# Layer-0 MoE combine feeding the layer-1 QKV phase: expert-output sum moved to an accumulating DMA, gate rows kept resident, load/normalise pipeline reordered

A Trainium2 kernel in Tile, reviewed for correctness before it was run.

## The reference

~~~python
import math
import jax, jax.numpy as jnp
from jax import lax
import numpy as np
D_MODEL = 1024
BATCH = 1
SEQ = 1024
DEPTH = 2
GRID_W = 64
CTX_LEN = 256
N_MIXERS = 2
EPS = 1e-6
D_RNN = 1024
RG_BLOCKS = 8
RG_BLOCK = D_RNN // RG_BLOCKS
CONV_W = 4
CONV_LEFT = 2
RG_C = 8.0
DA_HEADS = 8
DA_HEAD_DIM = D_MODEL // DA_HEADS // 2
ROPE_THETA = 10000.0
Q_BLOCK = 128
N_EXPERTS = 32
N_GROUPS = 4
EXPERTS_PER_GROUP = N_EXPERTS // N_GROUPS
TOP_K = 2
D_EXPERT = 512
MOE_BLOCK = 128
kernel_name = 'hybrid_rglru_diffattn_groupmoe_block'
def rms_norm(x, g):
    xf = x.astype(jnp.float32)
    y = xf * lax.rsqrt(jnp.mean(xf * xf, axis=-1, keepdims=True) + EPS)
    return y.astype(x.dtype) * g
def modulate(h, shift, scale):
    return h * (1.0 + scale) + shift
def adaln_chunks(cond, w_mod, b_mod):
    return jnp.split(jax.nn.silu(cond) @ w_mod + b_mod, 6, axis=-1)
def centred_dwconv(x, w, b):
    T = x.shape[1]
    xp = jnp.pad(x, ((0, 0), (CONV_LEFT, CONV_W - 1 - CONV_LEFT), (0, 0)))
    y = xp[:, 0:T] * w[0]
    for k in range(1, CONV_W):
        y = y + xp[:, k:k + T] * w[k]
    return y + b
def rglru_coeffs(u, wa, ba, wi, bi, lam):
    B_, T, _ = u.shape
    ur = u.reshape(B_, T, RG_BLOCKS, RG_BLOCK)
    r = jax.nn.sigmoid(jnp.einsum('btnk,nkj->btnj', ur, wa).reshape(B_, T, D_RNN) + ba)
    i = jax.nn.sigmoid(jnp.einsum('btnk,nkj->btnj', ur, wi).reshape(B_, T, D_RNN) + bi)
    log_a = -RG_C * r.astype(jnp.float32) * jax.nn.softplus(-lam.astype(jnp.float32))
    a = jnp.exp(log_a)
    b = jnp.sqrt(-jnp.expm1(2.0 * log_a)) * (i * u).astype(jnp.float32)
    return a, b
def _combine(left, right):
    a1, b1 = left
    a2, b2 = right
    return a1 * a2, a2 * b1 + b2
def linear_scan(a, b, h0, reverse):
    A, H = lax.associative_scan(_combine, (a, b), axis=1, reverse=reverse)
    if h0 is None:
        return H
    return H + A * h0[:, None, :]
def rglru_mixer(hx, hc, w_in, conv_w, conv_b, ga_w, ga_b, gx_w, gx_b, lam, w_out, need_ctx):
    def branches(h):
        y, u = jnp.split(h @ w_in, 2, axis=-1)
        return jax.nn.gelu(y), centred_dwconv(u, conv_w, conv_b)
    yx, ux = branches(hx)
    yc, uc = branches(hc)
    hs_x = None
    hs_c = None
    for d in range(2):
        rev = d == 1
        a_c, b_c = rglru_coeffs(uc, ga_w[d], ga_b[d], gx_w[d], gx_b[d], lam[d])
        h_c = linear_scan(a_c, b_c, None, rev)
        h0 = h_c[:, 0] if rev else h_c[:, -1]
        a_x, b_x = rglru_coeffs(ux, ga_w[d], ga_b[d], gx_w[d], gx_b[d], lam[d])
        h_x = linear_scan(a_x, b_x, h0, rev)
        hs_x = h_x if hs_x is None else hs_x + h_x
        hs_c = h_c if hs_c is None else hs_c + h_c
    out_x = (hs_x.astype(hx.dtype) * yx) @ w_out
    out_c = (hs_c.astype(hc.dtype) * yc) @ w_out if need_ctx else None
    return out_x, out_c
def rope_tables(n_tokens):
    n_rows = n_tokens // GRID_W
    row = jnp.repeat(jnp.arange(n_rows), GRID_W).astype(jnp.float32)
    col = jnp.tile(jnp.arange(GRID_W), n_rows).astype(jnp.float32)
    n_freq = DA_HEAD_DIM // 4
    inv = 1.0 / (ROPE_THETA ** (jnp.arange(n_freq, dtype=jnp.float32) / n_freq))
    ang = jnp.stack([row, col], axis=-1)[:, :, None] * inv
    ang = jnp.broadcast_to(ang[:, :, None, :], (n_tokens, 2, 2, n_freq)).reshape(n_tokens, DA_HEAD_DIM)
    return jnp.cos(ang), jnp.sin(ang)
def apply_rope(x, cos, sin):
    xr = x.reshape(x.shape[:-1] + (2, 2, DA_HEAD_DIM // 4))
    rot = jnp.concatenate([-xr[..., 1:2, :], xr[..., 0:1, :]], axis=-2).reshape(x.shape)
    c = cos[:, None, None, :].astype(x.dtype)
    s = sin[:, None, None, :].astype(x.dtype)
    return x * c + rot * s
def diff_softmax_attend(q, k, v, lam, subln_g, lambda_init):
    s = jnp.einsum('bhiqd,bhikd->bhiqk', q, k).astype(jnp.float32)
    p = jax.nn.softmax(s, axis=-1)
    w = p[:, :, 0] - lam * p[:, :, 1]
    o = jnp.einsum('bhqk,bhkv->bhqv', w.astype(v.dtype), v)
    return rms_norm(o, subln_g) * (1.0 - lambda_init)
def diff_attn_mixer(hx, hc, w_qkv, lam_vecs, subln_g, w_o, lambda_init, need_ctx):
    B_, S, _ = hx.shape
    C = hc.shape[1]
    def project(h):
        T = h.shape[1]
        q, k, v = jnp.split(h @ w_qkv, 3, axis=-1)
        return (q.reshape(B_, T, DA_HEADS, 2, DA_HEAD_DIM),
                k.reshape(B_, T, DA_HEADS, 2, DA_HEAD_DIM),
                v.reshape(B_, T, DA_HEADS, 2 * DA_HEAD_DIM))
    qx, kx, vx = project(hx)
    qc, kc, vc = project(hc)
    cos, sin = rope_tables(S)
    qx = apply_rope(qx, cos, sin)
    kx = apply_rope(kx, cos, sin)
    scale = DA_HEAD_DIM ** -0.5
    qk_heads = lambda t: jnp.transpose(t, (0, 2, 3, 1, 4))
    v_heads = lambda t: jnp.transpose(t, (0, 2, 1, 3))
    lf = lam_vecs.astype(jnp.float32)
    lam = jnp.exp(jnp.sum(lf[0] * lf[1])) - jnp.exp(jnp.sum(lf[2] * lf[3])) + lambda_init
    kc_h = qk_heads(kc)
    vc_h = v_heads(vc)
    k_all = jnp.concatenate([qk_heads(kx), kc_h], axis=3)
    v_all = jnp.concatenate([v_heads(vx), vc_h], axis=2)
    qx_h = qk_heads(qx) * scale
    nb = S // Q_BLOCK
    q_blocks = jnp.moveaxis(qx_h.reshape(B_, DA_HEADS, 2, nb, Q_BLOCK, DA_HEAD_DIM), 3, 0)
    o = lax.map(lambda qb: diff_softmax_attend(qb, k_all, v_all, lam, subln_g, lambda_init), q_blocks)
    o = jnp.transpose(o, (1, 0, 3, 2, 4)).reshape(B_, S, D_MODEL)
    out_x = o @ w_o
    out_c = None
    if need_ctx:
        oc = diff_softmax_attend(qk_heads(qc) * scale, kc_h, vc_h, lam, subln_g, lambda_init)
        out_c = jnp.transpose(oc, (0, 2, 1, 3)).reshape(B_, C, D_MODEL) @ w_o
    return out_x, out_c
def moe_ffn(h, router_w, router_bias, w_gate, w_up, w_down):
    N, D = h.shape
    s = jax.nn.sigmoid((h @ router_w).astype(jnp.float32))
    s_sel = s + router_bias.astype(jnp.float32)
    grp_score = lax.top_k(s_sel.reshape(N, N_GROUPS, EXPERTS_PER_GROUP), 2)[0].sum(-1)
    grp = jnp.argmax(grp_score, axis=-1)
    in_grp = (jnp.arange(N_EXPERTS) // EXPERTS_PER_GROUP)[None, :] == grp[:, None]
    _, idx = lax.top_k(jnp.where(in_grp, s_sel, -jnp.inf), TOP_K)
    wts = jnp.take_along_axis(s, idx, axis=-1)
    wts = wts / jnp.sum(wts, axis=-1, keepdims=True)
    e_flat = idx.reshape(-1)
    t_flat = jnp.repeat(jnp.arange(N), TOP_K)
    w_flat = wts.reshape(-1)
    order = jnp.argsort(e_flat)
    e_s, t_s, w_s = e_flat[order], t_flat[order], w_flat[order]
    counts = jnp.bincount(e_flat, length=N_EXPERTS)
    starts = jnp.cumsum(counts) - counts
    padded = ((counts + MOE_BLOCK - 1) // MOE_BLOCK) * MOE_BLOCK
    p_ends = jnp.cumsum(padded)
    p_starts = p_ends - padded
    dest = p_starts[e_s] + jnp.arange(N * TOP_K) - starts[e_s]
    n_blocks = -(-(N * TOP_K) // MOE_BLOCK) + N_EXPERTS
    P = n_blocks * MOE_BLOCK
    buf_tok = jnp.zeros((P,), jnp.int32).at[dest].set(t_s.astype(jnp.int32))
    buf_w = jnp.zeros((P,), jnp.float32).at[dest].set(w_s)
    blk_exp = jnp.minimum(jnp.searchsorted(p_ends, jnp.arange(n_blocks) * MOE_BLOCK, side='right'), N_EXPERTS - 1)
    xb = h[buf_tok].reshape(n_blocks, MOE_BLOCK, D)
    def expert_block(args):
        xblk, e = args
        return (jax.nn.silu(xblk @ w_gate[e]) * (xblk @ w_up[e])) @ w_down[e]
    yb = lax.map(expert_block, (xb, blk_exp)).reshape(P, D)
    return jnp.zeros_like(h).at[buf_tok].add(yb * buf_w[:, None].astype(yb.dtype))
def setup_inputs(seed: int = 0) -> dict:
    key = jax.random.key(seed)
    ks = iter(jax.random.split(key, 40))
    f32 = jnp.float32
    nrm = lambda shape, sc: jax.random.normal(next(ks), shape, f32) * sc
    n_rg = (DEPTH + N_MIXERS - 1) // N_MIXERS
    n_da = DEPTH // N_MIXERS
    D = D_MODEL
    a8 = jax.random.uniform(next(ks), (n_rg, 2, D_RNN), f32, 0.9, 0.999)
    p = a8 ** (1.0 / RG_C)
    rg_lambda = jnp.log(p) - jnp.log1p(-p)
    return {
        'x': nrm((BATCH, SEQ, D), 1.0),
        'c': nrm((BATCH, D), 1.0),
        'ctx': nrm((BATCH, CTX_LEN, D), 1.0),
        'c_ctx': nrm((D,), 1.0),
        'w_mod': nrm((DEPTH, D, 6 * D), 0.5 * D ** -0.5),
        'b_mod': nrm((DEPTH, 6 * D), 0.02),
        'norm1_g': 1.0 + nrm((DEPTH, D), 0.05),
        'norm2_g': 1.0 + nrm((DEPTH, D), 0.05),
        'rg_w_in': nrm((n_rg, D, 2 * D_RNN), D ** -0.5),
        'rg_conv_w': nrm((n_rg, CONV_W, D_RNN), CONV_W ** -0.5),
        'rg_conv_b': nrm((n_rg, D_RNN), 0.02),
        'rg_gate_a_w': nrm((n_rg, 2, RG_BLOCKS, RG_BLOCK, RG_BLOCK), RG_BLOCK ** -0.5),
        'rg_gate_a_b': nrm((n_rg, 2, D_RNN), 0.02),
        'rg_gate_x_w': nrm((n_rg, 2, RG_BLOCKS, RG_BLOCK, RG_BLOCK), RG_BLOCK ** -0.5),
        'rg_gate_x_b': nrm((n_rg, 2, D_RNN), 0.02),
        'rg_lambda': rg_lambda,
        'rg_w_out': nrm((n_rg, D_RNN, D), D_RNN ** -0.5),
        'da_w_qkv': nrm((n_da, D, 3 * D), D ** -0.5),
        'da_lambda': nrm((n_da, 4, DA_HEAD_DIM), 0.1),
        'da_subln_g': 1.0 + nrm((n_da, 2 * DA_HEAD_DIM), 0.05),
        'da_w_o': nrm((n_da, D, D), D ** -0.5),
        'router_w': nrm((D, N_EXPERTS), D ** -0.5),
        'router_bias': nrm((N_EXPERTS,), 0.01),
        'moe_w_gate': nrm((DEPTH, N_EXPERTS, D, D_EXPERT), D ** -0.5),
        'moe_w_up': nrm((DEPTH, N_EXPERTS, D, D_EXPERT), D ** -0.5),
        'moe_w_down': nrm((DEPTH, N_EXPERTS, D_EXPERT, D), D_EXPERT ** -0.5),
        'final_g': 1.0 + nrm((D,), 0.05),
    }
def reference(x, c, ctx, c_ctx, w_mod, b_mod, norm1_g, norm2_g, rg_w_in, rg_conv_w, rg_conv_b,
              rg_gate_a_w, rg_gate_a_b, rg_gate_x_w, rg_gate_x_b, rg_lambda, rg_w_out,
              da_w_qkv, da_lambda, da_subln_g, da_w_o, router_w, router_bias,
              moe_w_gate, moe_w_up, moe_w_down, final_g):
    B_, S, D = x.shape
    C = ctx.shape[1]
    cond_x = c[:, None, :]
    cond_c = c_ctx[None, None, :]
    i_rg = 0
    i_da = 0
    for layer in range(DEPTH):
        need_ctx = layer < DEPTH - 1
        shx1, scx1, gx1, shx2, scx2, gx2 = adaln_chunks(cond_x, w_mod[layer], b_mod[layer])
        shc1, scc1, gc1, shc2, scc2, gc2 = adaln_chunks(cond_c, w_mod[layer], b_mod[layer])
        hx = modulate(rms_norm(x, norm1_g[layer]), shx1, scx1)
        hc = modulate(rms_norm(ctx, norm1_g[layer]), shc1, scc1)
        if layer % N_MIXERS == 0:
            ox, oc = rglru_mixer(hx, hc, rg_w_in[i_rg], rg_conv_w[i_rg], rg_conv_b[i_rg],
                                 rg_gate_a_w[i_rg], rg_gate_a_b[i_rg], rg_gate_x_w[i_rg],
                                 rg_gate_x_b[i_rg], rg_lambda[i_rg], rg_w_out[i_rg], need_ctx)
            i_rg += 1
        else:
            lambda_init = 0.8 - 0.6 * math.exp(-0.3 * layer)
            ox, oc = diff_attn_mixer(hx, hc, da_w_qkv[i_da], da_lambda[i_da], da_subln_g[i_da],
                                     da_w_o[i_da], lambda_init, need_ctx)
            i_da += 1
        x = x + gx1 * ox
        hx2 = modulate(rms_norm(x, norm2_g[layer]), shx2, scx2)
        if need_ctx:
            ctx = ctx + gc1 * oc
            hc2 = modulate(rms_norm(ctx, norm2_g[layer]), shc2, scc2)
            tokens = jnp.concatenate([hx2.reshape(-1, D), hc2.reshape(-1, D)], axis=0)
            y = moe_ffn(tokens, router_w, router_bias, moe_w_gate[layer], moe_w_up[layer], moe_w_down[layer])
            x = x + gx2 * y[:B_ * S].reshape(B_, S, D)
            ctx = ctx + gc2 * y[B_ * S:].reshape(B_, C, D)
        else:
            y = moe_ffn(hx2.reshape(-1, D), router_w, router_bias, moe_w_gate[layer], moe_w_up[layer], moe_w_down[layer])
            x = x + gx2 * y.reshape(B_, S, D)
    return rms_norm(x, final_g)
_drawn_inputs = setup_inputs
def setup_inputs(seed=0):
    import zlib
    import numpy as np
    out = dict(_drawn_inputs(seed))
    spreads = {}
    factors = {'rg_gate_a_b': 6.961, 'rg_gate_x_b': 4.724, 'da_subln_g': 4.146}
    for name, (base, spread) in spreads.items():
        noise = np.random.default_rng([zlib.crc32(name.encode()), seed]).standard_normal(out[name].shape)
        drawn = base * np.exp(spread * noise) if base else spread * noise
        out[name] = __import__('jax').numpy.asarray(drawn.astype(out[name].dtype))
    for name, factor in factors.items():
        out[name] = (out[name] * factor).astype(out[name].dtype)
    return out
~~~

## The kernel before

This version passed the check below.

Parts that the change does not touch are left out, as marked.

~~~python
import math
from contextlib import ExitStack
import numpy as np
import concourse.bass as bass
import concourse.tile as tile
from concourse import mybir
from concourse._compat import with_exitstack
from concourse.masks import make_identity
F32 = mybir.dt.float32
F32R = mybir.dt.float32r
I32 = mybir.dt.int32
AF = mybir.ActivationFunctionType
OP = mybir.AluOpType
AX = mybir.AxisListType
PSUM = bass.MemoryType.PSUM
DRAM = bass.MemoryType.DRAM
P = 128
D = 1024
KD = D // P
S = 1024
C = 256
T = S + C
E = 32
F = 512
KF = F // P
NB = 8
UL = 2 + C + 2 + S + 1
UO = UL - 3
XO = C + 2
EPS = 1e-6
BIG = 1.0e30
HEADS = 8
HD = 64
LAMBDA_INIT = 0.8 - 0.6 * math.exp(-0.3)
XT = S // P
TT = T // P
OOB = 1 << 20
FIRST = [0, 2, 1, 3, 4, 5]
ORDER = [g * 8 + i for i in range(8) for g in range(4)]
NR = 6
NM = 20
B = P // 2
# ... lines 43 to 51 left out
def model(ctx, tc, A, out):
    nc = tc.nc
    ctx.enter_context(tc.manual_schedule())
    def pool(name, bufs=1, side=None, space=None):
# ... lines 56 to 60 left out
        return tc.alloc_tile_pool(name=name, bufs=bufs, reuse_waits="tile" if space is not DRAM else "pool", **kw)
    dram = pool("dram", space=DRAM)
    modd = [dram.tile([2, 6 * D], F32, name=f"modd{l}") for l in range(2)]
    hsyd = dram.tile([D - 2 * P, T], F32, name="hsyd")
    xd = dram.tile([T, D], F32, name="xd")
    xe = dram.tile([S, D], F32, name="xe")
    od = dram.tile([S, D], F32, name="od")
    h2d = [dram.tile([T, D], F32, name="h2d0"), dram.tile([S, D], F32, name="h2d1")]
    yd = [dram.tile([2 * T, D], F32, name="yd0"), dram.tile([2 * S, D], F32, name="yd1")]
    slotd = [dram.tile([E * T, 3], I32, name="slotd0"), dram.tile([E * S, 3], I32, name="slotd1")]
    const = pool("const")
    ident = const.tile([P, P], F32, name="ident")
    make_identity(nc, ident)
    side = const.tile([P, 1], F32, name="side")
    nc.vector.memset(side[:B], 0.0)
    nc.vector.memset(side[B:], 1.0)
    ones = const.tile([P, P], F32, name="ones")
    nc.gpsimd.memset(ones, 1.0)
    spacer = const.tile([1, 1], F32, name="spacer")
    ie = const.tile([P, E], F32, name="ie")
    nc.gpsimd.iota(ie.bitcast(I32), pattern=[[1, E]], base=0, channel_multiplier=0)
    nc.vector.tensor_scalar(ie, ie.bitcast(I32), 1.0 / 64.0, None, op0=OP.mult)
    nblk = const.tile([P, E], I32, name="nblk")
    wide = [const.tile([P, UO], F32, name=f"wide{i}") for i in range(3)]
    htp = pool("ht", side="right")
    hth = htp.tile([P, KD, T], F32R, name="hth")
    htl = htp.tile([P, KD, T], F32R, name="htl")
    modp = pool("modp")
    vec = modp.tile([P, 104], F32, name="vec")
    crg = modp.tile([P, 16], F32, name="crg")
    crn = modp.tile([P, 16], F32, name="crn")
    cs = modp.tile([P, KD, 32], F32, name="cs")
# ... lines 93 to 97 left out
    crow = pb.tile([16, P], F32, name="crow")
    nc.sync.dma_start(crow[0:8, :], A["c"].rearrange("o (j p) -> (o j) p", p=P))
    nc.sync.dma_start(crow[8:16, :], A["c_ctx"].rearrange("(j p) -> j p", p=P))
    vrow = pb.tile([104, P], F32, name="vrow")
# ... lines 102 to 108 left out
    def mod_load(l, r, j, eng):
        res = []
        for h in range(2):
            wm = modp.tile([P, 1024], F32, name="wm", bufs=5)
            c0 = r * 2048 + h * 1024
            eng.dma_start(wm, A["w_mod"][l].rearrange("(j p) n -> p j n", p=P)[:, j, c0:c0 + 1024])
            res.append(wm)
        return res
    bmod = modp.tile([P, 512], F32, name="bmod")
    nc.vector.memset(bmod, 0.0)
    def mod_bias(l, r, eng):
        for v in range(2):
            eng.dma_start(bmod[v:P:32, :], A["b_mod"][l, r * 2048:(r + 1) * 2048].rearrange("(g n) -> g n", g=4))
    def mod_mm(ps, wm, j):
        for g in range(4):
            nc.tensor.matmul(ps[32 * g:32 * g + 32, :], cs[:, j, :], wm[g // 2][:, (g % 2) * 512:(g % 2 + 1) * 512],
                             start=(j == 0), stop=(j == KD - 1), tile_position=(0, 32 * g))
    def mod_out(l, r, ps):
        mt = modp.tile([P, 512], F32, name="mt", tag="wm", bufs=5)
# ... lines 128 to 131 left out
    mcol = [pl.tile([P, 2, 16], F32, name=f"mcol{l}") for l, pl in enumerate((modp, const))]
# ... lines 133 to 140 left out
    def mod_steps(rounds, pspool, tag, eng, beng, rest, ctag):
        todo = []
        for l, r in rounds:
            nxt = mod_load(l, r, 0, eng)
            for step in todo:
                step()
# ... lines 147 to 150 left out
            ps = pspool.tile([P, 512], F32, name="mps", tag=tag, bufs=1)
            for j in range(KD):
                cur = nxt
                if j + 1 < KD:
                    nxt = mod_load(l, r, j + 1, eng)
                mod_mm(ps, cur, j)
                if j + 1 < KD:
                    yield
            todo = [lambda l=l, r=r, ps=ps: mod_out(l, r, ps)]
            if r == 0:
                mt = mod_out(l, r, ps)
                def cols(l=l, mt=mt):
                    ps = pspool.tile([P, 512], F32, name="cps", tag=ctag[0], bufs=ctag[1])
# ... lines 164 to 168 left out
    def rsqrt_start(pl, sums, n, tag="rs", width=D):
        v = pl.tile([P, n], F32, name=tag + "v", bufs=2)
        w = pl.tile([P, n], F32, name=tag + "w", bufs=2)
# ... lines 172 to 181 left out
    def rsqrt_alu(pl, dst, sums, n, tag="rs", width=D):
        v = [pl.tile([P, n], F32, name=f"{tag}v{k}", bufs=1) for k in range(3)]
        w = pl.tile([P, n], F32, name=tag + "w", bufs=1)
        g = pl.tile([P, n], I32, name=tag + "g", bufs=1)
# ... lines 186 to 201 left out
    vps = psA.tile([P, 512], F32, name="vps", tag="mod", bufs=1)
    nc.tensor.transpose(vps[:, :16], crow, ident[:16, :16])
    nc.scalar.activation(cs[:, :, 0:2].rearrange("p j v -> p v j"), vps[:, :16].rearrange("p (v j) -> p v j", v=2), AF.Silu)
    def src_tok(k):
        rows = A["ctx"][0] if k == 0 else A["x"][0, (k - 1) * 2 * P:k * 2 * P, :]
        return rows.rearrange("(a p) d -> p a d", p=P)
    def bcast_mod(dst, l, v, ch, n=D):
        nc.sync.dma_start(dst, modd[l][v, ch * D:ch * D + n].partition_broadcast(P))
    def mod_rows(pl, l, v, ch_shift, ch_scale, gname, tag, gt=None):
        g = pl.tile([P, D], F32, name=f"g{tag}", bufs=1)
        s = pl.tile([P, D], F32, name=f"s{tag}", bufs=1)
        if gt is None:
            gt = pl.tile([P, D], F32, name=f"n{gname}")
            nc.sync.dma_start(gt, A[gname][l].partition_broadcast(P))
        bcast_mod(s, l, v, ch_shift)
        bcast_mod(g, l, v, ch_scale)
        nc.vector.scalar_tensor_tensor(g, g, 1.0, gt, op0=OP.add, op1=OP.mult)
        return g, s, gt
    raws = {}
    def w_raw(key, src):
        raw = rawp.tile([P, KD, P], F32, name="raw", bufs=2)
# ... lines 223 to 225 left out
    def w_split(key):
        raw = raws.pop(key)
        wh = wsp.tile([P, KD, P], F32R, name="wh", bufs=2)
        wl = wsp.tile([P, KD, P], F32R, name="wl", bufs=2)
# ... lines 230 to 236 left out
    def load_g(b):
        gr = pcp.tile([P, 4, P], F32, name="gr", bufs=1)
# ... lines 239 to 241 left out
    def split_g(b):
        gr = raws.pop(("g", b))
        gh = pcp.tile([P, 4, P], F32R, name="gh", bufs=1)
        gl = pcp.tile([P, 4, P], F32R, name="gl", bufs=1)
# ... lines 246 to 253 left out
    sums = pb.tile([P, TT], F32, name="sums")
    rstds = pb.tile([P, TT], F32, name="rstds")
    def b_load(k):
        xn[k] = pb.tile([P, 2, D], F32, name="xt", bufs=TT // 2)
        nc.sync.dma_start(xn[k], src_tok(k))
    def b_sq(k):
        for a in range(2):
            sq = pb.tile([P, D], F32, name="sq", bufs=1)
# ... lines 262 to 267 left out
    def b_trans(k):
        ht_ps[k] = [psA.tile([P, KD, P], F32, name="pt", tag="pt", bufs=2) for a in range(2)]
# ... lines 270 to 289 left out
    def b_low(k, engines):
        c = slice(2 * k * P, 2 * (k + 1) * P)
        hi, lo = (w[:, :, c].rearrange("p j (a t) -> p j a t", a=2) for w in (hth, htl))
        h = turned(k)
        for a, eng in enumerate(engines):
            eng.tensor_tensor(lo[:, :, a, :], h[:, :, a, :], hi[:, :, a, :].bitcast(F32), OP.subtract)
    PIECES = [(0, C), (C, 512), (C + 512, 512)]
    GP = [(0, 512), (512, 512), (1024, UO - 1024)]
# ... lines 298 to 303 left out
    def u_piece(i, w):
        pu = psA.tile([P, 512], F32, name="u0", tag="u0", bufs=2)
# ... lines 306 to 337 left out
    vps = psA.tile([P, 512], F32, name="vps", tag="u0", bufs=2)
# ... lines 339 to 341 left out
    t0 = pb.tile([P, 16], F32, name="t0")
    t1 = pb.tile([P, 16], F32, name="t1")
    t2 = pb.tile([P, 16], F32, name="t2")
# ... lines 345 to 385 left out
    empty = pb.tile([P, E * T // P, 3], I32, name="empty")
# ... lines 387 to 394 left out
    upad = pcp.tile([P, UL], F32, name="upad")
# ... lines 396 to 418 left out
    def proj(key, tag, evac):
        w = ws.pop(key)
        for i, pc in enumerate(PIECES):
            ps = psC.tile([P, 512], F32, name="ps_" + tag, tag="uy", bufs=4)
# ... lines 423 to 426 left out
    def u_conv(b):
        uc = wide[2] if b % 2 == 0 else pcp.tile([P, UO], F32, name="uc", bufs=1)
# ... lines 429 to 432 left out
        uh = pcp.tile([P, UO], F32R, name="uh")
        ul = pcp.tile([P, UO], F32R, name="ul")
        hi_lo(nc, uh, ul, uc)
        uts[b] = (uc, uh, ul)
    def gates(b):
# ... lines 438 to 440 left out
        for q in (2, 0, 1, 3):
            d = q % 2
            o = pcp.tile([P, UO], F32, name=f"gate{q}", bufs=2 if q == 2 else 1)
            bias = vec[:, (40 if q < 2 else 56) + d * 8 + b:(40 if q < 2 else 56) + d * 8 + b + 1]
            for (c0, n) in GP:
                ps = psC.tile([P, 512], F32, name="ps_g", tag="g", bufs=3)
# ... lines 447 to 450 left out
    def recur_a(b, gts):
        uc = uts.pop(b)[0]
        ts = []
        for d in range(2):
            r, i = gts[d], gts[2 + d]
            nc.vector.tensor_tensor(i, i, uc, OP.mult)
            tt_ = pcp.tile([P, UO], F32, name=f"tanh{d}")
            qq = wide[b % 2]
            col = slice(d * 8 + b, d * 8 + b + 1)
            nc.scalar.activation(tt_, r, AF.Tanh, scale=crn[:, col])
# ... lines 461 to 488 left out
    def y_evac(b):
        ys[b] = wide[b % 2][:, 0:T]
        def evac(i, ps):
            c0, n = PIECES[i]
# ... lines 493 to 504 left out
    pu = psC.tile([P, 512], F32, name="ps_u", tag="uy", bufs=4)
# ... lines 506 to 540 left out
    def y_piece(w, i, tag, bufs):
        ps = psC.tile([P, 512], F32, name="ps_y", tag=tag, bufs=bufs)
# ... lines 543 to 564 left out
    while fillers:
        fill()
    sty = wide[2][:, 0:D - 2 * P]
    nc.sync.dma_start(sty.rearrange("p (b t) -> p b t", t=P), hsyd.rearrange("(b p) t -> p b t", p=P)[:, :, C:C + P])
    early = {j: rawp.tile([P, KD, P], F32, name="raw", bufs=2).rearrange("p k t -> p (k t)") for j in range(2)}
    early.update({j: modp.tile([P, D], F32, name="wm", bufs=5) for j in range(2, 7)})
# ... lines 571 to 591 left out
    def post_mixer(l, N, variant, prep, w_src, x_src, x_dst, groups, w_col=None, head=None, early=None):
# ... lines 593 to 595 left out
        def weights_pool():
            st["mraw"] = pool("mraw")
            st["raws"] = [st["mraw"].tile([P, 2048], F32, name=f"wr{i}") for i in range(NR)]
# ... lines 599 to 601 left out
        parts = [(gup.tile([P, 2 * D], F32R, name=f"wh{i}"), gup.tile([P, 2 * D], F32R, name=f"wl{i}")) for i in range(4)]
        pst = pool("pst", side="right")
        sts = {}
        def bank(kind, bufs):
            if "ps" in st:
                return st["ps"].tile([P, 512], F32, name=kind, bufs=bufs)
            return head.ps.tile([P, 512], F32, name=kind, tag="m", bufs=3)
# ... lines 609 to 619 left out
        def split(i, between=None):
            if i < n:
                src = prep(3, sts[i], bank, i)
                sh = pst.tile([P, KD, P], F32R, name="sth", bufs=2)
                sl = pst.tile([P, KD, P], F32R, name="stl", bufs=2)
# ... lines 625 to 641 left out
        upper = pd.tile([P, P], F32, name="upper")
        nc.gpsimd.affine_select(upper, ones, pattern=[[1, P]], compare_op=OP.is_gt, fill=0.0, base=0,
                                channel_multiplier=-1)
        rwt = pd.tile([P, KD, E], F32, name="rwt")
        rbt = pd.tile([P, E], F32, name="rbt")
        def raw_tile():
            return pd.tile([P, D if head else D - 2 * P], F32, name="straw", bufs=3 if head else 2)
        xt, o, h2s, h2t, scat = {}, {}, {}, {}, []
        lgt = pd.tile([P, n, E], F32, name="lgt")
        def load(i):
            if i < n:
                if i not in sts:
                    sts[i] = prep(0, raw_tile(), bank, i)
                xt[i] = pd.tile([P, D], F32, name="xres", bufs=3)
# ... lines 656 to 665 left out
        def w_load(j):
            name, bufs = [("h2", 2), ("h2", 2), ("xres", 3), ("xres", 3), ("h2t", 1), ("gate0", 1), ("gm0", 1),
                          ("sm0", 1)][j]
            raw = pd.tile([P, D], F32, name=name, bufs=bufs)
# ... lines 670 to 672 left out
        macc = pd.tile([P, E], F32, name="macc")
        row = pd.tile([P, 2, n, 4], I32, name="row")
        def rows_load():
            nc.sync.dma_start(rbt, A["router_bias"].partition_broadcast(P))
            nc.sync.dma_start(rwt, A["router_w"].rearrange("(j p) e -> p j e", p=P))
            gt = raw_tile() if head else pd.tile([P, D], F32, name="h2", bufs=2)
            nc.sync.dma_start(gt, A["norm2_g"][l].partition_broadcast(P))
            for v in sorted({variant(t) for t in range(n)}):
                g1 = pd.tile([P, D], F32, name=f"gate{v}", bufs=1)
                bcast_mod(g1, l, v, 2)
                g2, s2, _ = mod_rows(pd, l, v, 3, 4, "norm2_g", f"m{v}", gt)
                rows[v] = (g1, g2, s2)
# ... lines 685 to 694 left out
        def norm(i):
            _, g2, s2 = rows[variant(i)]
            x1 = xt.pop(i)
            h2 = pd.tile([P, D], F32, name="h2", bufs=2)
            ss = pd.tile([P, 1], F32, name="ss2", bufs=2)
            nc.scalar.activation(h2, x1, AF.Square, accum_out=ss)
            nc.gpsimd.dma_start(x_dst(i), x1)
            rstd = pd.tile([P, 1], F32, name="rstd2", bufs=2)
# ... lines 703 to 707 left out
        def trans(i):
            h2 = h2s.pop(i)
            h2t[i] = pd.tile([P, D], F32, name="h2t", bufs=1).rearrange("p (j t) -> p j t", j=KD)
# ... lines 711 to 723 left out
        def router(a, m):
            mx = max(g[1] for g in groups)
            B3, B4 = [P, m, E], [P, 2, m, E]
            def tl(nm, shape, axis=1):
                full = pd.tile(list(shape[:axis]) + [mx] + list(shape[axis + 1:]), F32, name=nm, bufs=1)
# ... lines 729 to 776 left out
        def slots(a, m):
# ... lines 778 to 786 left out
            rank = pd.tile([P, 2, m], F32, name=f"rank{m}", bufs=1)
# ... lines 788 to 901 left out
    def st0(step, raw, ps, t):
# ... lines 903 to 907 left out
        c0 = t * P + C if t < XT else (t - XT) * P
        return [(0, v)] + [(KD - 2 + i, wide[i][:, c0:c0 + P].unsqueeze(1)) for i in range(2)]
    def x_in(t):
        return A["x"][0, t * P:(t + 1) * P, :] if t < XT else A["ctx"][0, (t - XT) * P:(t - XT + 1) * P, :]
# ... lines 912 to 914 left out
    def moe(l, N, mraw, raws, keep=False):
# ... lines 916 to 920 left out
        raws = raws + [(pm if i in ends else pr).tile([P, 2 * D], F32, name=f"wr{i}") for i in range(NR, NM)]
        tabs = pm.tile([P, NB64, E, 3], I32, name="tabs")
        flat = pm.tile([P, 1, 3], I32, name="tabj")
        halves = [w[:, i * 512:(i + 1) * 512] for w in wide for i in range(2)]
        xfs, x1s, xms = halves[0:2], halves[2:4], halves[4:6]
        xt = pm.tile([P, 4, P], F32, name="xt")
        act = pm.tile([P, F], F32, name="act")
        hm = pm.tile([P, F], F32, name="hm")
        ht = pm.tile([P, KF, B], F32, name="ht")
        yms = [pm.tile([P, F], F32, name=f"ym{i}") for i in range(2)]
        curs = [pm.tile([P, 3], I32, name=f"cur{i}") for i in range(3)]
        p_x = ps.tile([P, 4, P], F32, name="p_x")
        p_g = ps.tile([P, F], F32, name="p_g")
        p_h = ps.tile([P, KF, B], F32, name="p_h")
        p_y = ps.tile([P, F], F32, name="p_y")
# ... lines 936 to 938 left out
        h2v = h2d[l][0:N, :].rearrange("n (h d) -> (n h) d", h=2)
        ydv = yd[l][0:2 * N, :].rearrange("n (h d) -> (n h) d", h=2)
        def tab_load(j0, j1):
            for h in range(2):
# ... lines 943 to 1046 left out
                            nc.gpsimd.dma_start(flat[h * B:(h + 1) * B, 0, :], slotd[l][0:E * N, :].rearrange(
                                "(j p e) c -> j p e c", e=E, p=B)[bass.ds(j, 1), :, ORDER[e], :].rearrange(
                                    "o p c -> (o p) c"))
                        halve(flat)
                        gather(xms[0], flat[:, 0, 0:1])
                        x_t(xms[0])
                        gate_up(e)
                        turn(None, e, curs[2])
                        nc.gpsimd.tensor_copy(curs[2], flat[:, 0, :])
                    if nxt is not None:
                        x_t(nxt)
                    nc.gpsimd.tensor_copy(curs[e % 2], curs[2])
            with more.Else():
                turn(nxt, *prev)
                nc.gpsimd.tensor_copy(curs[e % 2], tab(e, b))
        for e in range(5):
            know(e)
        for xb in halves:
            nc.vector.memset(xb, 0.0)
        for k in range(NR, NM):
            load(k)
        tab_load(0, 1)
        halve(tabs[:, 0])
        fetch(0, 0)
        fetch(1, 0)
        tab_load(1, NB64)
        for j in range(1, NB64):
            halve(tabs[:, j])
        x_t(rows_of(0, 0))
        fetch(0, 1)
        for e in range(E):
            n = count(ORDER[e])
            know(e + 5)
            expect(e, 0)
            gate_up(e)
            fetch(e + 1, 1)
            fetch(e + 2, 0)
            finish(e, 0, (e - 1, curs[(e - 1) % 2]))
            for k in ([] if e == 0 else [6 * e - 2, 6 * e - 1]) + list(range(6 * e, 6 * e + 4)):
                load(k + NM)
        down(E - 1)
        y_out(curs[(E - 1) % 2])
        ps.release()
        pr.release()
        if keep:
            tail = [w[:, 0:D] for w in wide[:2]]
            bcast_mod(tail[0], l, 0, 5)
            nc.sync.dma_start(tail[1], A["final_g"].partition_broadcast(P))
            return pm, [last[t] for t in range(N // P)] + tail
        pm.release()
    moe(0, T, *mraw)
    mraw[0].release()
    pw = pool("pw", side="right")
    pa = pool("pa", side="right")
    htp = pool("ht1", side="right")
    hth = htp.tile([P, KD, T], F32R, name="hth")
    htl = htp.tile([P, KD, T], F32R, name="htl")
    con3 = pool("con3")
    pq = pool("pq")
    pe_ = pool("pe")
    psE = pool("psE", space=PSUM)
    wqkv = A["da_w_qkv"][0].rearrange("(j p) n -> p j n", p=P)
    qkvw = {}
    qraw = {}
    def qkv_load(h):
        for s_ in range(3):
            for k in range(2):
                raw = pw.tile([P, 4, P], F32, name="qraw", bufs=6)
                c0 = s_ * D + h * P
                nc.sync.dma_start(raw, wqkv[:, k * 4:(k + 1) * 4, c0:c0 + P])
                qraw[(h, s_, k)] = raw
    def qkv_split(h, eng):
        wh = pw.tile([P, KD, 384], F32R, name="qwh", bufs=1)
        wl = pw.tile([P, KD, 384], F32R, name="qwl", bufs=1)
        for s_ in range(3):
            for k in range(2):
                sl = (slice(None), slice(k * 4, k * 4 + 4), slice(s_ * P, s_ * P + P))
                raw = qraw.pop((h, s_, k))
                nc.scalar.copy(wh[sl], raw)
                eng.tensor_tensor(wl[sl], raw, wh[sl].bitcast(F32), OP.subtract)
        qkvw[h] = (wh, wl)
    cost = pa.tile([P, XT, HD], F32, name="cost")
    sint = pa.tile([P, XT, HD], F32, name="sint")
    nc.sync.dma_start(cost, A["rope_cos"].rearrange("(t p) d -> p t d", p=P))
    nc.sync.dma_start(sint, A["rope_sin"].rearrange("(t p) d -> p t d", p=P))
    nlam = pq.tile([P, 1], F32, name="nlam")
    ssq = con3.tile([P, XT, HEADS], F32, name="ssq")
    sub = con3.tile([P, 1], F32, name="sub")
    nc.sync.dma_start(sub, A["da_subln_g"].rearrange("o p -> p o"))
    nc.vector.tensor_scalar(sub, sub, 1.0 - LAMBDA_INIT, None, op0=OP.mult)
    lvp = pw.tile([P, 4, P], F32, name="qraw", bufs=6).rearrange("p a b -> p (a b)")
    lv = lvp[:, 0:4 * HD].rearrange("p (a d) -> p a d", a=4)
    nc.sync.dma_start(lvp[:, 0:4 * HD], A["da_lambda"][0].rearrange("a d -> (a d)").partition_broadcast(P))
    lp = lvp[:, 4 * HD:6 * HD].rearrange("p (a d) -> p a d", a=2)
    ls = pe_.tile([P, 2], F32, name="ls")
    nc.vector.tensor_tensor(lp, lv[:, 0::2, :], lv[:, 1::2, :], OP.mult)
    nc.vector.tensor_reduce(ls, lp, AX.X, OP.add)
    nc.scalar.activation(ls, ls, AF.Exp)
    nc.vector.tensor_tensor(nlam, ls[:, 1:2], ls[:, 0:1], OP.subtract)
    nc.scalar.activation(ls, ls, AF.Sqrt)
    nc.vector.tensor_scalar(nlam, nlam, -LAMBDA_INIT, None, op0=OP.add)
    KT, KL, KC, V = [], [], [], []
    def kv_tiles(pl, i):
        KT.append(pl.tile([P, 2, T], F32R, name=f"KT{i}"))
        KL.append(pl.tile([P, T], F32R, name=f"KL{i}"))
        KC.append(pl.tile([P, C], F32R, name=f"KC{i}"))
        V.append((pq if i == 0 else pl).tile([P, TT, P], F32, name=f"V{i}"))
    kv_tiles(pa, 0)
    QS = {}
    QK = {}
    def qkv(h, t, pp, tag, nb):
        wh, wl = qkvw[h]
        c0, n = (0, 384) if t < XT else (P, 256)
        acc = pp.tile([P, 512], F32, name="qkv", tag=tag, bufs=nb)
        tc_ = slice(t * P, (t + 1) * P)
        for j in range(KD):
            mm3(nc, acc[:, :n], hth[:, j, tc_], htl[:, j, tc_], wh[:, j, c0:c0 + n], wl[:, j, c0:c0 + n],
                j == 0, j == KD - 1)
        nc.scalar.copy(V[h % 2][:, t, :], acc[:, n - P:n])
        qk = pa.tile([P, 4, 2, HD], F32, name="qk", bufs=3)
        if t < XT:
            t1 = pa.tile([P, 256], F32, name="rt1")
            t2 = pa.tile([P, 256], F32, name="rt2")
            nc.vector.tensor_tensor(t1.rearrange("p (r d) -> p r d", d=HD), acc[:, 0:256].rearrange("p (r d) -> p r d", d=HD),
                                    cost[:, t:t + 1, :].to_broadcast([P, 4, HD]), OP.mult)
            v5 = lambda ap: ap.rearrange("p (r a s f) -> p r a s f", r=4, a=2, s=2)
            sv = sint[:, t, :].rearrange("p (a s f) -> p a s f", a=2, s=2)
            for s_ in range(2):
                nc.vector.tensor_tensor(v5(t2)[:, :, :, s_, :], v5(acc[:, 0:256])[:, :, :, 1 - s_, :],
                                        sv[:, :, s_, :].unsqueeze(1).to_broadcast([P, 4, 2, 16]), OP.mult)
            dup = lambda ap: ap.rearrange("p (r d) -> p r d", d=HD).unsqueeze(2).to_broadcast([P, 4, 2, HD])
            nc.vector.tensor_tensor(qk, dup(t1), dup(t2), OP.add)
        else:
            nc.vector.tensor_copy(qk[:, 2:4, :, :],
                                  acc[:, 0:P].rearrange("p (r d) -> p r d", d=HD).unsqueeze(2).to_broadcast([P, 2, 2, HD]))
        QK[(h, t)] = qk
    def qk_t(h, t, pp, tag, nb):
        qk = QK.pop((h, t))
        b = h % 2
        pt = pp.tile([P, 4, P], F32, name="qkt", tag=tag, bufs=nb)
        tc_ = slice(t * P, (t + 1) * P)
        for i in range(0 if t < XT else 2, 4):
            nc.tensor.transpose(pt[:, i, :], qk[:, i, :, :].rearrange("p a d -> p (a d)"), ident)
        if t < XT:
            qs = pq.tile([P, 2, P], F32R, name="QS", bufs=9)
            QS[(h, t)] = qs
            nc.scalar.copy(qs, pt[:, 0:2, :])
        nc.scalar.copy(KT[b][:, :, tc_], pt[:, 2:4, :])
        def low():
            if t < XT:
                nc.vector.tensor_tensor(qs[HD:P, 0, :], pt[HD:P, 0, :], qs[HD:P, 0, :].bitcast(F32), OP.subtract)
                nc.vector.tensor_tensor(qs[0:HD, 1, :], pt[0:HD, 1, :], qs[0:HD, 1, :].bitcast(F32), OP.subtract)
                nc.vector.tensor_tensor(KL[b][0:HD, tc_], pt[0:HD, 2, :], KT[b][0:HD, 0, tc_].bitcast(F32), OP.subtract)
            else:
                nc.vector.tensor_tensor(KC[b][:, (t - XT) * P:(t - XT + 1) * P], pt[:, 2, :],
                                        KT[b][:, 0, tc_].bitcast(F32), OP.subtract)
            nc.vector.tensor_tensor(KL[b][HD:P, tc_], pt[HD:P, 3, :], KT[b][HD:P, 1, tc_].bitcast(F32), OP.subtract)
        return low
    grow = {}
    def e_gate(v):
        grow[v] = wide[0][:, 0:D]
        bcast_mod(grow[v], 0, v, 5)
    e_gate(0)
    qkv_load(0)
    qkv_split(0, nc.vector)
    ex, ey, ez, er, hps, eh = {}, {}, {}, {}, {}, {}
    def e_load_y(t):
        ey[t] = pe_.tile([P, D], F32, name="cy0", bufs=5)
        ez[t] = wide[1 + t % 2][:, 0:D]
        nc.sync.dma_start(ey[t], yd[0][t * P:(t + 1) * P, :])
        nc.sync.dma_start(ez[t], yd[0][T + t * P:T + (t + 1) * P, :])
    def e_load_x(t):
        ex[t] = pe_.tile([P, D], F32, name="cx", bufs=3)
        nc.sync.dma_start(ex[t], xd[t * P:(t + 1) * P, :])
    def e_sum(t, eng):
        eng.tensor_tensor(ey[t], ey[t], ez.pop(t), OP.add)
    def e_scale(t):
        nc.vector.tensor_tensor(ey[t], ey[t], grow[0 if t < XT else 1], OP.mult)
        if t == XT - 1:
            e_gate(1)
    def e_add(t, eng):
        eng.tensor_tensor(ex[t], ex[t], ey[t], OP.add)
        if t < XT:
            nc.gpsimd.dma_start(xe[t * P:(t + 1) * P, :], ex[t])
    def e_root(t):
        ss = pe_.tile([P, 1], F32, name="ess", bufs=2)
        nc.scalar.activation(ey[t], ex[t], AF.Square, accum_out=ss)
        er[t] = rsqrt_start(pe_, ss, 1, "er")
    def e_norm(t):
        rstd = pe_.tile([P, 1], F32, name="erstd", bufs=2)
        rsqrt_end(rstd, er.pop(t))
        nc.vector.tensor_scalar(ey[t], ex.pop(t), rstd, None, op0=OP.mult)
    def e_trans(t):
        hps[t] = psE.tile([P, KD, P], F32, name="ept", bufs=2)
        eh[t] = ey.pop(t)
        transpose_tile(hps[t], eh[t])
    def e_evac(t):
        pt = hps.pop(t)
        v = 0 if t < XT else 1
        h = eh[t].rearrange("p (j t) -> p j t", j=KD)
        for j in range(KD):
            nc.scalar.activation(h[:, j, :], pt[:, j, :], AF.Identity, bias=mcol[1][:, v, j:j + 1],
                                 scale=mcol[1][:, v, 8 + j:9 + j])
        nc.scalar.copy(hth[:, :, t * P:(t + 1) * P], h)
    def e_low(t):
        h = eh.pop(t).rearrange("p (j t) -> p j t", j=KD)
        c = slice(t * P, (t + 1) * P)
        nc.vector.tensor_tensor(htl[:, :, c], h, hth[:, :, c].bitcast(F32), OP.subtract)
    def on(t, f, *args):
        if 0 <= t < TT:
            return f(t, *args)
    e_load_x(0)
    e_load_y(0)
    e_load_y(1)
    e_load_x(1)
    e_sum(0, nc.vector)
    e_scale(0)
    e_add(0, nc.vector)
    e_root(0)
    e_load_y(2)
    e_load_x(2)
    e_sum(1, nc.gpsimd)
    e_norm(0)
    e_scale(1)
    e_add(1, nc.vector)
    e_trans(0)
    e_root(1)
    e_sum(2, nc.gpsimd)
    e_scale(2)
    e_evac(0)
    e_norm(1)
    e_load_y(3)
    e_add(2, nc.gpsimd)
    e_low(0)
    e_trans(1)
    e_root(2)
    e_load_y(4)
    e_load_x(3)
    e_sum(3, nc.gpsimd)
    for t in range(TT):
        on(t + 5, e_load_y)
        on(t + 4, e_load_x)
        on(t + 3, e_scale)
        on(t + 2, e_norm)
        on(t + 1, e_evac)
        on(t + 3, e_add, nc.gpsimd)
        on(t + 4, e_sum, nc.gpsimd)
        on(t + 1, e_low)
        qkv(0, t, psE, "qkv", 2)
        on(t + 3, e_root)
        on(t + 2, e_trans)
        if t > 0:
            qk_t(0, t - 1, psE, "qkt", 2)()
    qk_t(0, TT - 1, psE, "qkt", 2)()
    psE.release()
    pe_.release()
    pf = pool("pf")
    kv_tiles(pf, 1)
    qkv_load(1)
    qkv_split(1, nc.vector)
    psF = pool("psF", space=PSUM)
    p1, p2, wT = (w[:, 0:T] for w in wide)
    wT = wT.rearrange("p (k t) -> p k t", t=P)
    sc_ = psF.tile([P, 2, T], F32, name="sc")
    flat = sc_.rearrange("p h t -> p (h t)")
    SP = [[(0, 512), (512, 512), (1024, 256)], [(0, 256), (256, 512), (768, 512)]]
    stat = {}
    ots = {}
    def scores(h, i, late=None):
        b = h % 2
        qs = QS.pop((h, i))
        def piece(half, k, first):
            c0, n = SP[half][k]
            o = flat[:, half * T + c0:half * T + c0 + n]
            if not first and (half, k) == (0, 2):
                nc.tensor.matmul(o, qs[:, 0, :], KC[b], start=False, stop=True)
            elif first:
                nc.tensor.matmul(o, qs[:, half, :], KT[b][:, half, c0:c0 + n], start=True, stop=False)
            else:
                r = slice(half * HD, (half + 1) * HD)
                nc.tensor.matmul(o, qs[r, half, :], KL[b][r, c0:c0 + n], start=False, stop=True,
                                 tile_position=(half * HD, 0))
        for (half, k, first) in ((0, 0, 1), (0, 1, 1), (1, 0, 1), (1, 1, 1), (0, 0, 0), (1, 0, 0), (0, 1, 0), (1, 1, 0)):
            piece(half, k, first)
        if late is not None:
            late()
        for (half, k, first) in ((0, 2, 1), (0, 2, 0), (1, 2, 1), (1, 2, 0)):
            piece(half, k, first)
    def softmax(h, i):
        st = pf.tile([P, 8], F32, name="st", bufs=3)
        for half in range(2):
            nc.vector.tensor_reduce(st[:, half:half + 1], sc_[:, half, :], AX.X, OP.max)
            nc.vector.tensor_scalar(st[:, 2 + half:3 + half], st[:, half:half + 1], -0.125, None, op0=OP.mult)
        for half, p in ((0, p1), (1, p2)):
            nc.scalar.activation(p, sc_[:, half, :], AF.Exp, bias=st[:, 2 + half:3 + half], scale=0.125,
                                 accum_out=st[:, 4 + half:5 + half])
        stat[(h, i)] = st
    def weigh(h, i):
        st = stat[(h, i)]
        nc.vector.reciprocal(st[:, 6:8], st[:, 4:6])
        nc.vector.scalar_tensor_tensor(st[:, 0:1], st[:, 4:5], st[:, 7:8], nlam, op0=OP.mult, op1=OP.mult)
        nc.vector.scalar_tensor_tensor(p1, p2, st[:, 0:1], p1, op0=OP.mult, op1=OP.add)
    def w_t():
        for g in range(3):
            n = 4 if g < 2 else 2
            pt = psF.tile([P, 4, P], F32, name="wtp", tag="m", bufs=3)
            for j in range(n):
                k = g * 4 + j
                nc.tensor.transpose(pt[:, j, :], p1[:, k * P:(k + 1) * P], ident)
            nc.scalar.copy(wT[:, g * 4:g * 4 + n, :], pt[:, 0:n, :])
    def p_v(h, i):
        st = stat.pop((h, i))
        po = psF.tile([P, 512], F32, name="po", tag="m", bufs=3)
        for k in range(TT):
            nc.tensor.matmul(po[:, 0:P], wT[:, k, :], V[h % 2][:, k, :], start=(k == 0), stop=(k == TT - 1))
        ot = pf.tile([P, P], F32, name="ot", bufs=3)
        sq = pf.tile([P, P], F32, name="osq", bufs=1)
        nc.scalar.activation(ot, po[:, 0:P], AF.Copy, scale=st[:, 6:7])
        nc.scalar.activation(sq, ot, AF.Square, accum_out=ssq[:, i, h:h + 1])
        if h + 1 < HEADS:
            nc.gpsimd.dma_start(od[i * P:(i + 1) * P, h * P:(h + 1) * P], ot)
        else:
            ots[i] = ot
    steps = [(h, i) for h in range(HEADS) for i in range(XT)]
    todo = {0: [0, 1], 1: [2], 2: [3], 3: [4], 4: [5], 5: [6], 6: [7, 8], 7: [9]}
    pend = []
    prev = []
    def flush():
        while pend:
            qk_t(*pend.pop(0), psF, "m", 3)()
    def step(h, i, more=None):
        scores(h, i, flush if i == 0 else None)
        if prev:
            w_t()
        low = [qk_t(*a, psF, "m", 3) for a in pend] if i == XT - 1 else []
        if low:
            pend.clear()
        if more is not None:
            more()
        if h == HEADS - 1:
            p_v(*prev.pop())
        softmax(h, i)
        for f in low:
            f()
        if prev:
            p_v(*prev.pop())
        prev.append((h, i))
    for h in range(HEADS - 1):
        for i in range(XT):
            if i == 0 and h + 2 < HEADS:
                qkv_load(h + 2)
            step(h, i)
            new = todo[i]
            if i == XT - 1:
                for t in new:
                    qkv(h + 1, t, psF, "m", 3)
            weigh(h, i)
            if i < XT - 1:
                for t in new:
                    qkv(h + 1, t, psF, "m", 3)
            flush()
            pend += [(h + 1, t) for t in new]
            if i == XT - 1 and h + 2 < HEADS:
                qkv_split(h + 2, nc.gpsimd)
    class last_head:
        ps = psF
        @staticmethod
        def first(i, more=None):
            if i < XT:
                step(HEADS - 1, i, more)
            else:
                w_t()
                more()
                p_v(*prev.pop())
            if i == 0:
                htp.release()
                pa.release()
                pw.release()
        @staticmethod
        def second(i):
            if i < XT:
                weigh(HEADS - 1, i)
            if i == 0:
                rsqrt_alu(pf, ssq[:, :, 0:HEADS - 1], ssq[:, :, 0:HEADS - 1], XT * (HEADS - 1), "ors", P)
        @staticmethod
        def close():
            psF.release()
            pf.release()
            pq.release()
    def st1(step, raw, bank, t):
        h = HEADS - 1
        c = h * P
        if step == 0:
            nc.sync.dma_start(raw[:, 0:c], od[t * P:(t + 1) * P, 0:c])
            return raw
        if step == 1:
            for k in range(h):
                d = slice(k * P, (k + 1) * P)
                nc.scalar.activation(raw[:, d], raw[:, d], AF.Copy, scale=ssq[:, t, k:k + 1])
            return
        if step == 2:
            rsqrt_alu(con3, ssq[:, t, h:], ssq[:, t, h:], 1, "orl", P)
            nc.vector.tensor_scalar(raw[:, c:], ots.pop(t), ssq[:, t, h:], None, op0=OP.mult)
            return
        res = []
        for g in range(2):
            pt = bank("pt2", 2).rearrange("p (a b) -> p a b", a=4)
            for j in range(4):
# ... lines 1455 to 1463 left out
    for t in range(XT):
        y0 = pz.tile([P, D], F32, name="cy0", bufs=XT)
        y1 = pz.tile([P, D], F32, name="cy1", bufs=XT)
        nc.sync.dma_start(y0, yd[1][t * P:(t + 1) * P, :])
        nc.sync.dma_start(y1, yd[1][S + t * P:S + (t + 1) * P, :])
        zy.append((y0, y1))
    zs = pz.tile([P, XT], F32, name="zs")
    rz = pz.tile([P, XT], F32, name="rz")
# ... lines 1472 to 1505 left out
_INS = ["x", "c", "ctx", "c_ctx", "w_mod", "b_mod", "norm1_g", "norm2_g", "rg_w_in", "rg_conv_w", "rg_conv_b",
        "rg_gate_a_w", "rg_gate_a_b", "rg_gate_x_w", "rg_gate_x_b", "rg_lambda", "rg_w_out", "da_w_qkv", "da_lambda",
        "da_subln_g", "da_w_o", "router_w", "router_bias", "moe_w_gate", "moe_w_up", "moe_w_down", "final_g"]
def kernel(**inputs):
# ... lines 1510 to 1515 left out
    for n, a in data.items():
        arrays[f"in_{n}_dram"] = a
        aps[n] = nc.dram_tensor(f"in_{n}_dram", a.shape, mybir.dt.from_np(a.dtype), kind="ExternalInput").ap()
    out = nc.dram_tensor("out_0_dram", (1, S, D), F32, kind="ExternalOutput").ap()
# ... lines 1520 to 1524 left out
~~~

## The change

The phase adds the two expert outputs of each token tile, scales them by the layer-0 gate, adds the residual, normalises, transposes and feeds QKV for head 0. The change loads the first output on the sync queue and lets a GpSimd DMA with `accum_op=OP.add` add the second in place, which removes the separate engine add and its staging in `wide[1]` and `wide[2]`. With `wide[1]` free, `wide[0]` and `wide[1]` hold both gate rows for the whole phase. One `e_load` per tile replaces the split loads, and the prologue and steady loop are reordered around it.

~~~diff
--- before.py
+++ after.py
@@ -1201,32 +1201,20 @@
                 nc.vector.tensor_tensor(KC[b][:, (t - XT) * P:(t - XT + 1) * P], pt[:, 2, :],
                                         KT[b][:, 0, tc_].bitcast(F32), OP.subtract)
             nc.vector.tensor_tensor(KL[b][HD:P, tc_], pt[HD:P, 3, :], KT[b][HD:P, 1, tc_].bitcast(F32), OP.subtract)
         return low
-    grow = {}
-    def e_gate(v):
-        grow[v] = wide[0][:, 0:D]
-        bcast_mod(grow[v], 0, v, 5)
-    e_gate(0)
-    qkv_load(0)
-    qkv_split(0, nc.vector)
-    ex, ey, ez, er, hps, eh = {}, {}, {}, {}, {}, {}
-    def e_load_y(t):
+    grow = {v: wide[v][:, 0:D] for v in range(2)}
+    ex, ey, er, hps, eh = {}, {}, {}, {}, {}
+    def e_load(t):
         ey[t] = pe_.tile([P, D], F32, name="cy0", bufs=5)
-        ez[t] = wide[1 + t % 2][:, 0:D]
+        ex[t] = pe_.tile([P, D], F32, name="cx", bufs=3)
         nc.sync.dma_start(ey[t], yd[0][t * P:(t + 1) * P, :])
-        nc.sync.dma_start(ez[t], yd[0][T + t * P:T + (t + 1) * P, :])
-    def e_load_x(t):
-        ex[t] = pe_.tile([P, D], F32, name="cx", bufs=3)
+        nc.gpsimd.dma_start(ey[t], yd[0][T + t * P:T + (t + 1) * P, :], accum_op=OP.add)
         nc.sync.dma_start(ex[t], xd[t * P:(t + 1) * P, :])
-    def e_sum(t, eng):
-        eng.tensor_tensor(ey[t], ey[t], ez.pop(t), OP.add)
-    def e_scale(t):
+    def e_add(t):
         nc.vector.tensor_tensor(ey[t], ey[t], grow[0 if t < XT else 1], OP.mult)
-        if t == XT - 1:
-            e_gate(1)
-    def e_add(t, eng):
-        eng.tensor_tensor(ex[t], ex[t], ey[t], OP.add)
+        nc.vector.tensor_tensor(ex[t], ex[t], ey[t], OP.add)
+    def e_store(t):
         if t < XT:
             nc.gpsimd.dma_start(xe[t * P:(t + 1) * P, :], ex[t])
     def e_root(t):
         ss = pe_.tile([P, 1], F32, name="ess", bufs=2)
@@ -1254,47 +1242,39 @@
         nc.vector.tensor_tensor(htl[:, :, c], h, hth[:, :, c].bitcast(F32), OP.subtract)
     def on(t, f, *args):
         if 0 <= t < TT:
             return f(t, *args)
-    e_load_x(0)
-    e_load_y(0)
-    e_load_y(1)
-    e_load_x(1)
-    e_sum(0, nc.vector)
-    e_scale(0)
-    e_add(0, nc.vector)
+    for v in range(2):
+        bcast_mod(grow[v], 0, v, 5)
+    for t in range(3):
+        e_load(t)
+    qkv_load(0)
+    e_load(3)
+    e_add(0)
     e_root(0)
-    e_load_y(2)
-    e_load_x(2)
-    e_sum(1, nc.gpsimd)
+    e_store(0)
+    qkv_split(0, nc.vector)
     e_norm(0)
-    e_scale(1)
-    e_add(1, nc.vector)
     e_trans(0)
+    e_add(1)
     e_root(1)
-    e_sum(2, nc.gpsimd)
-    e_scale(2)
+    e_store(1)
     e_evac(0)
+    e_add(2)
+    e_root(2)
+    e_store(2)
     e_norm(1)
-    e_load_y(3)
-    e_add(2, nc.gpsimd)
     e_low(0)
     e_trans(1)
-    e_root(2)
-    e_load_y(4)
-    e_load_x(3)
-    e_sum(3, nc.gpsimd)
     for t in range(TT):
-        on(t + 5, e_load_y)
-        on(t + 4, e_load_x)
-        on(t + 3, e_scale)
+        on(t + 4, e_load)
+        on(t + 3, e_add)
+        on(t + 3, e_root)
+        on(t + 3, e_store)
+        on(t + 1, e_evac)
         on(t + 2, e_norm)
-        on(t + 1, e_evac)
-        on(t + 3, e_add, nc.gpsimd)
-        on(t + 4, e_sum, nc.gpsimd)
         on(t + 1, e_low)
         qkv(0, t, psE, "qkv", 2)
-        on(t + 3, e_root)
         on(t + 2, e_trans)
         if t > 0:
             qk_t(0, t - 1, psE, "qkt", 2)()
     qk_t(0, TT - 1, psE, "qkt", 2)()
~~~

## The check

The check is the build for the chip, then a run in the instruction-level simulator with its race detector on. The run must end, and the outputs must be finite and agree with the reference within bounds. The ways it can end:

A. it passes
B. a data race: two accesses to the same memory (SBUF, PSUM or DRAM) that nothing orders, a PSUM bank conflict among them
C. a semaphore race: a wait that different increments can meet, or an increment or clear that is not ordered with a wait and can change what the wait sees
D. deadlock or hang: instructions wait on each other for ever, whether the build finds the cycle, the simulator stops, or the run times out
E. NaN or inf turns up in an output or on the way
F. wrong values: finite, but they differ from the reference by more than the check allows
G. a read of memory that was never written or still holds another tile's data, or an access out of bounds
H. the build refuses the kernel: no space, an operand or instruction that the hardware rules do not allow, or a check of the builder such as low-precision accumulation
I. the chip stops the program with an error

## The review, before the run

**Slots of `cx` (bufs=3), the riskiest point.** `ex[t]` lives from `e_load(t)` to `e_norm(t)`, and `e_store(t)` also reads it.
- In the loop, `on(t + 4, e_load)` reuses the slot of `ex[t+1]`. Its norm was emitted in trip t-1, or in the prologue for t=0, so this is sound.
- In the prologue, `e_load(3)` stands before `e_add(0)`, `e_root(0)`, `e_store(0)` and `e_norm(0)`. The fourth `cx` tile is therefore written in program order before the first has been read.
- The kernel runs under `tc.manual_schedule()`. If slots are handed out strictly along the traced list, the build finds no free slot here.
- If only each queue keeps its order, the `ex[3]` DMA simply waits. The sync queue then holds both gate rows, loads 0 to 2, the six `qraw` loads, `ey[3]` and `ex[3]`.
- Releasing `ex[0]` needs Vector, Scalar and GpSimd work fed by loads 0 and `qraw`, all ahead of `ex[3]`. The fourth accumulate needs only `ey[3]`, also ahead. No cycle exists, and placing `qkv_load(0)` before `e_load(3)` fits a deliberate wait.

**Slots of `cy0` (bufs=5).** `ey[t]` or `eh[t]` lives until `e_low(t)`. Load t+4 takes the slot of t-1, whose `e_low` was emitted two trips earlier, or in the prologue for tile 0. Safe.

**`er` v/w and `ess` (bufs=2).** `e_root(t+3)` now precedes `e_norm(t+2)`, so two are live (2 and 3 in trip 0; 1 and 2 in the prologue). The third is always finished by then. This fits exactly.

**PSUM.** `ept` takes 2×2 banks, `qkv` 2 and `qkt` 2, which makes eight. The sequence is trans 0, evac 0, trans 1, evac 1, trans 2, so at most two `ept` tiles are live. Safe.

**The accumulating DMA.** The sync DMA writes `ey[t]`, then `nc.gpsimd.dma_start(ey[t], ..., accum_op=OP.add)` rewrites it.
- They are on different queues, so only a completion wait orders them. The Trainium skill's DMA page requires that wait and allows accumulation only when issued from GpSimd, as here.
- Both name the same tile, so Tile sees a write after a write and adds the wait. The Vector multiply then depends on the accumulate.
- Both operands are F32, so there is no cast. Each destination element is named once.
- The source rows `T + t*P` are those the old `ez` load read, and they keep their dependency on the MoE scatter into `yd[0]`.

**Gate rows.** `grow[0]` and `grow[1]` sit in `wide[0]` and `wide[1]`; 1024 columns fit in `UO` = 1282. Nothing else in the phase now writes them. `p1` and `p2` overwrite them only after tile 9 has been scaled. Tiles 8 and 9 use row 1, as before.

**In-place chain.** Multiply into `ey`, add into `ex`, Square into `ey`, norm into `ey`, transpose, evac, low: the per-tile order is unchanged. `e_store` reads `ex` before its slot is reused. `xe` is still written for t below 8 only.

**QKV feed.** `qkv(0, t)` needs `e_evac(t)` and `e_low(t)`, emitted in trip t-1 or the prologue. `e_evac(t+1)` follows `e_trans(t+1)` of the previous trip. `qkv_split(0)` still precedes the first `qkv`, and `lvp`'s `qraw` slot has had its last use before `qkv_load(0)`.

**Numerics.** The sum is the same fp32 `y0 + y1`, and the scale and residual add are unchanged. No routing change is expected.

**Least trust:** `e_load(3)` before `e_norm(0)`. It passes if manual order binds each queue rather than the whole traced list, which the visible code does not settle. The dependency graph is acyclic, so a pass is somewhat more likely.

A 0.57, B 0.04, C 0.01, D 0.25, E 0.01, F 0.02, G 0.05, H 0.04, I 0.01

Forecast: A

## The result

The version passed the check. It also gave the right result on a Trainium2 chip.

## An earlier try

An earlier version of this change produced NaN or inf:

~~~text
NonfiniteError: xe_63 has 131072 nan elements, 100%
~~~

From that version to this one:

~~~diff
--- before.py
+++ after.py
@@ -1245,26 +1245,29 @@
             return f(t, *args)
     for v in range(2):
         bcast_mod(grow[v], 0, v, 5)
     for t in range(3):
         e_load(t)
     qkv_load(0)
     e_load(3)
     e_add(0)
     e_root(0)
+    e_store(0)
     qkv_split(0, nc.vector)
     e_norm(0)
     e_trans(0)
     e_add(1)
     e_root(1)
+    e_store(1)
     e_evac(0)
     e_add(2)
     e_root(2)
+    e_store(2)
     e_norm(1)
     e_low(0)
     e_trans(1)
     for t in range(TT):
         on(t + 4, e_load)
         on(t + 3, e_add)
         on(t + 3, e_root)
         on(t + 3, e_store)
         on(t + 1, e_evac)
~~~

## Why

**The rows of `xe`.** The old `e_add` also stored the tile. The change splits that into `e_add` and `e_store`, so each of tiles 0 to 7 now needs its own store call. The loop's `on(t + 3, e_store)` starts at tile 3 in trip 0. Only the prologue's `e_store(0)`, `e_store(1)` and `e_store(2)` cover the first three tiles.

The earlier try decides this point. Those three calls are its only difference from the passing version, and it ended with `xe_63 has 131072 nan elements, 100%`. One tile is 128 × 1024 = 131072 elements, so a whole tile of `xe` was NaN. This is what the simulator puts in memory that was never written. The message does not say which of the three tiles was met, and the line that reads `xe` is not printed.

**Fourth `cx` tile with `bufs=3`.** In code order, `e_load(3)` comes first. Then come the users of `ex[0]`: `e_add(0)`, `e_root(0)`, `e_store(0)` and `e_norm(0)`. The load of `ex[3]` therefore waits for work that is written after it. The pass shows that this wait resolves. The printed order explains how, if each queue runs in code order:
- `qkv_split(0, nc.vector)` stands before `e_norm(0)` on Vector and needs the `qraw` tiles. Their loads come from `qkv_load(0)`, which stands before `e_load(3)` on the sync queue.
- `e_store(0)` stands behind tile 3's accumulating DMA on the GpSimd queue. That DMA needs `ey[3]`, and inside `e_load` the `ey` load precedes the `ex` load on the sync queue.

Two slips would close a cycle by this reasoning; neither was run.
- With `e_load(3)` moved ahead of `qkv_load(0)`, `ex[3]` would wait for `e_norm(0)`. That sits behind the split, which would wait for `qraw` loads stuck behind `ex[3]`.
- With `ex` loaded before `ey` inside `e_load`, `ex[3]` would wait for `e_store(0)`. That sits behind tile 3's accumulate, which would wait for an `ey[3]` load stuck behind `ex[3]`.

**Loop slots.** Trip t loads tile t+4 into the `cx` slot of tile t+1, whose norm stands in trip t-1, or in the prologue for trip 0. The `cy0` slot of tile t-1 was last used by `e_low(t-1)`, in trip t-2 or in the prologue for tile 0. With `e_root(t+3)` ahead of `e_norm(t+2)`, two `er` sets are live, which matches `bufs=2`.

**The accumulate.** `nc.sync.dma_start(ey[t], ...)` and the GpSimd DMA with `accum_op=OP.add` write the same tile from different queues. Naming the same tile gives Tile the dependency, and the run with the race detector was clean. If the second DMA reached those bytes through memory that Tile did not track, nothing would order the two; not run.

**Gate rows.** `wide[0]` and `wide[1]` hold both rows because the `ez` staging is gone. Tile 9 is scaled in trip 6, and the first `softmax`, which writes `p1` and `p2`, comes after the loop. Had `ez` stayed in `wide[1 + t % 2]`, it would have overwritten row 1; not run.

**Not settled.** The runs do not show how long `ex[3]` waits, or how manual scheduling grants slots beyond the fact that this order builds and ends. The body of `rsqrt_start` is partly left out, and `rsqrt_end` is not printed at all.

## On a chip

The Trainium skill's page "DMA: Bandwidth & Descriptors" says an accumulating DMA reads its destination and writes it later, with nothing holding the bytes in between. The addition therefore rests on the wait for the first load's semaphore, whose timing on a chip a simulator pass leaves open. The right result reported on a Trainium2 chip supports that wait, but nothing shown covers other timings.

## The review in hindsight

The forecast was right. The deciding step was to take the fourth `cx` tile as the riskiest point and follow the queues: "The fourth accumulate needs only `ey[3]`, also ahead. No cycle exists". It also saw that `qkv_load(0)` stands before `e_load(3)`, which is the order that keeps the wait acyclic.

There is one real gap, at the place where the earlier try broke. The review wrote "`xe` is still written for t below 8 only". That checks the upper limit in `if t < XT`, not that every lower tile is stored. After `e_store` was split from `e_add`, coverage had to be counted: 0, 1 and 2 in the prologue, 3 onward from `on(t + 3, e_store)`. The same sentence is also true of the version with NaN in `xe`.

The 0.25 on deadlock reflected a doubt that the printed lines do not fully settle, since they do not show how manual scheduling grants a slot. The pass rules out the reading in which the build finds no free slot at `e_load(3)`.

## What to carry to other kernels

When a helper that computes and stores is split in two, list the indices of every call to both halves, prologue and loop, and compare the lists. Here the loop began at tile 3 and the first three stores were lost until the prologue named them.
When a load is issued before the last use of the slot it takes, walk each queue from that load to the release. Check that whatever the release needs from the load's own queue, directly or through other queues, stands ahead of the load there, and that none of it stands behind a user of that load on another queue.
